# A change to a kernel

A Trainium2 kernel in Tile. Each change is traced through the code before it is run; then its result is given, and at the end why.

## The inputs

From the reference program:

~~~python
D_MODEL = 1024
BATCH = 1
SEQ = 512
DEPTH = 1
POOL_WINDOWS = (2, 4, 8, 16)
POOL_GROUPS = len(POOL_WINDOWS)
POOL_WIDTH = D_MODEL // 2
POOL_GW = POOL_WIDTH // POOL_GROUPS
N_HEADS = 16
HEAD_DIM = 64
N_KV_GROUPS = 2
HPG = N_HEADS // N_KV_GROUPS
NSA_WIDTH = N_HEADS * HEAD_DIM
KV_WIDTH = N_KV_GROUPS * HEAD_DIM
CMP_LEN = 32
CMP_STRIDE = 16
CMP_HIDDEN = 256
SEL_BLOCK = 64
N_SEL = 16
WINDOW = 512
Q_BLOCK = 64
SEL_BONUS = 1e4
NEG_INF = -1e30
ROPE_THETA = 10000.0
D_FF = 4 * D_MODEL
RMS_EPS = 1e-6
IN_SIZES = (POOL_WIDTH, NSA_WIDTH, KV_WIDTH, KV_WIDTH, KV_WIDTH, KV_WIDTH, KV_WIDTH, KV_WIDTH, 3 * N_HEADS, 2 * D_MODEL)
N_IN = sum(IN_SIZES)
IN_SPLITS = tuple(int(v) for v in np.cumsum(IN_SIZES)[:-1])
kernel_name = 'hybrid_pool_nsa_gated_trunk'
_drawn_inputs = setup_inputs
def setup_inputs(seed: int = 0) -> dict:
    key = jax.random.key(seed)
    ks = jax.random.split(key, 20)
    f32 = jnp.float32
    def nrm(k, shape, fan_in):
        return jax.random.normal(k, shape, f32) * (fan_in ** -0.5)
    return {
        'x': jax.random.normal(ks[0], (BATCH, SEQ, D_MODEL), f32),
        'norm_mix': 1.0 + 0.05 * jax.random.normal(ks[1], (DEPTH, D_MODEL), f32),
        'w_in': nrm(ks[2], (DEPTH, D_MODEL, N_IN), D_MODEL),
        'w_pool': nrm(ks[3], (DEPTH, POOL_GROUPS, POOL_GW, POOL_GW), POOL_GW),
        'pool_scale': 1.0 + 0.1 * jax.random.normal(ks[4], (DEPTH, POOL_WIDTH), f32),
        'pe_k': 0.1 * jax.random.normal(ks[5], (DEPTH, CMP_LEN, HEAD_DIM), f32),
        'pe_v': 0.1 * jax.random.normal(ks[6], (DEPTH, CMP_LEN, HEAD_DIM), f32),
        'w_ck1': nrm(ks[7], (DEPTH, CMP_LEN * HEAD_DIM, CMP_HIDDEN), CMP_LEN * HEAD_DIM),
        'w_ck2': nrm(ks[8], (DEPTH, CMP_HIDDEN, HEAD_DIM), CMP_HIDDEN),
        'w_cv1': nrm(ks[9], (DEPTH, CMP_LEN * HEAD_DIM, CMP_HIDDEN), CMP_LEN * HEAD_DIM),
        'w_cv2': nrm(ks[10], (DEPTH, CMP_HIDDEN, HEAD_DIM), CMP_HIDDEN),
        'w_proj_pool': nrm(ks[11], (DEPTH, POOL_WIDTH, D_MODEL), POOL_WIDTH),
        'w_proj_nsa': nrm(ks[12], (DEPTH, NSA_WIDTH, D_MODEL), NSA_WIDTH),
        'w_out': nrm(ks[13], (DEPTH, D_MODEL, D_MODEL), D_MODEL),
        'norm_mlp': 1.0 + 0.05 * jax.random.normal(ks[14], (DEPTH, D_MODEL), f32),
        'w_ff1': nrm(ks[15], (DEPTH, D_MODEL, D_FF), D_MODEL),
        'w_ff2': nrm(ks[16], (DEPTH, D_FF, D_MODEL), D_FF),
        'norm_final': 1.0 + 0.05 * jax.random.normal(ks[17], (D_MODEL,), f32),
    }
def setup_inputs(seed=0):
    import zlib
    import numpy as np
    out = dict(_drawn_inputs(seed))
    spreads = {}
    factors = {'pe_k': 8.0, 'pe_v': 3.605}
    for name, (base, spread) in spreads.items():
        noise = np.random.default_rng([zlib.crc32(name.encode()), seed]).standard_normal(out[name].shape)
        drawn = base * np.exp(spread * noise) if base else spread * noise
        out[name] = __import__('jax').numpy.asarray(drawn.astype(out[name].dtype))
    for name, factor in factors.items():
        out[name] = (out[name] * factor).astype(out[name].dtype)
    return out
~~~

## The kernel

This version passes the check below. Parts that the changes do not touch are left out, as marked.

~~~python
from collections import deque
from contextlib import ExitStack
import numpy as np
import concourse.bacc as bacc
import concourse.bass as bass
import concourse.tile as tile
from concourse import mybir
from concourse._compat import with_exitstack
from concourse.bass_utils import run_bass_kernel_spmd
from concourse.masks import make_identity
F32 = mybir.dt.float32
FR = mybir.dt.float32r
AF = mybir.ActivationFunctionType
ALU = mybir.AluOpType
AX = mybir.AxisListType
D = 1024
S = 512
DFF = 4096
NH = 16
NPAIR = NH // 2
DH = 64
NT = S // 128
S_BANKS, T_BANKS, F_BANKS = 3, 2, 2
LAG, PLAG = 4, 2
P_BUFS, PT_BUFS = 5, 3
CMP_AT = 3
BIG = 1e30
EPS = 1e-6
C_COS, C_SIN, C_MASK, C_COSC, C_SINC, C_RC, C_VAL, C_CM = 0, 512, 1024, 1536, 1568, 1600, 1616, 1620
N_CST = 1620 + 128
# ... lines 31 to 35 left out
    def tables(pos):
        ang = (inv[p % (DH // 2)][:, None] * pos.astype(np.float32)[None, :]).astype(np.float32)
        return np.cos(ang).astype(np.float32), (np.sin(ang).astype(np.float32) * sign)
# ... lines 39 to 51 left out
def trunk(ctx: ExitStack, tc: tile.TileContext, A, out):
    nc = tc.nc
    PE, ACT, DVE, POOL = nc.tensor, nc.scalar, nc.vector, nc.gpsimd
    PSUM = bass.MemoryType.PSUM
    def pool(name, **kw):
        return tc.tile_pool(name=name, bufs=1, reuse_waits="tile", **kw)
# ... lines 58 to 61 left out
    w_pp, w_pn, w_o = A["w_proj_pool"][0], A["w_proj_nsa"][0], A["w_out"][0]
    w_f1, w_f2 = A["w_ff1"][0], A["w_ff2"][0]
    cp = ctx.enter_context(pool("const"))
    wp = ctx.enter_context(pool("weights"))
    ident = cp.tile([128, 128], F32, name="ident")
    eps_t = cp.tile([128, 1], F32, name="eps_t")
    R1 = cp.tile([128, 8, S], FR, name="R1")
    R2 = cp.tile([128, 8, S], FR, name="R2")
    MA = cp.tile([128, 8, S], F32, name="MA")
    GB = cp.tile([128, 8, S], F32, name="GB")
    GBf = GB.rearrange("p j t -> p (j t)")
    WL, LD = [], []
    RAW = 4
    def add_w(key, ap):
        WL.append((key, len(LD)))
        LD.append((ap, None))
    def cols(w, c0, n=128):
        return w[:, c0:c0 + n].rearrange("(k p) c -> p k c", p=128)
    def add_cols(key, w, c0):
        add_w(key, [(cols(w, c0), 0)])
    def add_rows(key, w, r0, c0):
        add_w(key, [(w[r0:r0 + 256, c0:c0 + 512].rearrange("(k p) c -> p k c", p=128), 0)])
    def add_key(k):
        i = int(k[-1]) if k[-1].isdigit() else None
        if k in IN_COLS:
            add_cols(k, w_in, IN_COLS[k])
        elif k[:2] in ("wk", "wv"):
            w = A["w_c" + k[1] + "1"][0]
            add_w(k, [(w[512 * i:512 * i + 512, :].rearrange("(k p) c -> p k c", p=128), 0)])
        elif k[0] == "V":
            k0, k1 = ((0, 3), (3, 6), (6, 8))[i]
            wv = w_in[k0 * 128:k1 * 128, :].rearrange("(k p) c -> p k c", p=128)
            add_w(k, [(wv[:, :, 1920:2048], 0), (wv[:, :, 2176:2352], 128)])
        elif k == "wpool":
            add_w(k, [(w_pool.rearrange("g c d -> c g d"), 0)])
        elif k[:2] == "pp":
            add_w(k, [(w_pp[:, 256 * i:256 * i + 256].rearrange("(k p) c -> p k c", p=128), 0)])
        else:
            c0 = {"u": 0, "q": 512, "ga": 2352, "gb": 3376}[k[:-1]]
            add_cols(k, w_in, c0 + 128 * i)
    IN_COLS = {"ck": 1536, "cv": 1664, "ks": 1792, "kw": 2048}
    P1 = ("ck ks u0 wk0 wk1 u1 wk2 u2 kw wk3 cv V0 V1 V2 wv0 u3 wv1 q0 wv2 wpool ga0 ga1 wv3 ga2 q1 "
          "ga3 ga4 ga5 q2 ga6 ga7 pp0 pp1 pp2 pp3").split()
    FILL2 = "gb0 q3 q4 q5 gb1 gb2 q6 gb3 q7 gb4 gb5 gb6 gb7".split()
    for k in P1 + FILL2:
        add_key(k)
    for j in range(8):
        add_cols(f"pn{j}", w_pn, 128 * j)
    for h in range(2):
        for i in range(4):
            add_rows(f"wo{h}{i}", w_o, 256 * i, 512 * h)
    GROUPS = {}
    FIRST = ("A11", "A12"), ("S1", "S3", "S2"), ("A22", "S4")
    IN_TURN = ("A11", "S2", "S3", "S1", "A12", "A22", "S4")
    def add_group(c, g):
        c0 = 1024 * c + 512 * g
        GROUPS[c, g] = {"raw": {}, "at": {}}
        for q in ("11", "21", "22", "12"):
            r0, o = 512 * (int(q[1]) - 1), c0 + 256 * (int(q[0]) - 1)
            GROUPS[c, g]["at"][q] = len(LD)
            LD.append(([(w_f1[r0:r0 + 512, o:o + 256].rearrange("(k p) c -> p k c", p=128), 0)], (c, g, q)))
    for c in range(4):
        for g in range(2):
            add_group(c, g)
        if c == 0:
            order = [(g, o) for os in FIRST[:1] for o in os for g in range(2)]
            order += [(g, o) for os in FIRST[1:] for g in range(2) for o in os]
        else:
            order = [(g, o) for g in range(2) for o in IN_TURN]
        for g, o in order:
            WL.append((f"{o}{c}{g}", (c, g, o)))
        for h in range(2):
            for i in range(4):
                add_rows(f"f2{c}{h}{i}", w_f2, 1024 * c + 256 * i, 512 * h)
    dest = {}
    raws, hls = {}, {}
    st = {"load": 0, "prep": 0, "use": 0, "kept": 0}
    spare, slots_hl = [], []
    def emit_load():
        i = st["load"]
        if i >= len(LD):
            return False
        segs, quarter = LD[i]
        a = segs[0][0].shape[1]
        b = sum(s.shape[2] for s, _ in segs)
        assert a * b <= 1024
        if quarter is None and not strassen_on() or st["kept"] < RAW:
            st["kept"] += strassen_on()
            t = wp.tile([128, 1024], F32, tag="raw", bufs=RAW, name=f"raw{i}")
        elif spare:
            t = spare.pop(0)
        else:
            return False
        st["load"] += 1
        v = t[:, :a * b].rearrange("p (a b) -> p a b", a=a)
        for s, o in segs:
            nc.sync.dma_start(v[:, :, o:o + s.shape[2]], s)
        if quarter is None:
            raws[i] = (t, a, b)
        else:
            GROUPS[quarter[:2]]["raw"][quarter[2]] = t
        return True
    def strassen_on():
        return st["load"] >= GROUPS[0, 0]["at"]["11"]
    def give_back(*tiles):
        spare.extend(tiles)
        while spare and strassen_on() and emit_load():
            pass
    part = {}
    mode = {"pool": False, "first": True}
    def slot_of(i):
        if not isinstance(WL[i][1], int) or st["kept"]:
            n = len(slots_hl)
            if n < 2:
                slots_hl.append([wp.tile([128, 1024], FR, tag=f"w{e}", bufs=2, name=f"w{e}{i}") for e in "hl"])
            else:
                slots_hl.append(slots_hl.pop(0))
            return slots_hl[-1]
        return [wp.tile([128, 1024], FR, tag=f"w{e}", bufs=2, name=f"w{e}{i}") for e in "hl"]
    def group_steps(i):
        c, g, o = WL[i][1]
        G = GROUPS[c, g]
        while len(G["raw"]) < 4:
            assert emit_load()
        r = G["raw"]
        sm = GBf[:, 1024 + 1024 * g:2048 + 1024 * g]
        src = {"A11": r["11"], "A12": r["12"], "A22": r["22"], "S1": sm, "S2": r["11"], "S3": r["21"], "S4": r["12"]}[o]
        h, l = slot_of(i)
        ACT.activation(h, src, AF.Copy)
        yield
        DVE.tensor_tensor(l, src, h.bitcast(F32), op=ALU.subtract)
        if o == "A11":
            yield
            DVE.tensor_tensor(sm, r["21"], r["22"], op=ALU.add)
            yield
            DVE.tensor_tensor(r["21"], r["11"], r["21"], op=ALU.subtract)
            yield
            DVE.tensor_tensor(r["11"], sm, r["11"], op=ALU.subtract)
        elif o == "A12":
            yield
            DVE.tensor_tensor(r["12"], r["12"], r["11"], op=ALU.subtract)
        G["done"] = G.get("done", "") + o
        dead = {"S3": "21", "A22": "22", "S4": "12"}.get(o)
        if o in ("A12", "S2") and "A12" in G["done"] and "S2" in G["done"]:
            dead = "11"
        hls[i] = tuple(x.rearrange("p (a b) -> p a b", a=4) for x in (h, l))
        if dead:
            give_back(r[dead])
    def emit_prep_half():
        i = st["prep"]
        if i >= len(WL):
            return
        if not isinstance(WL[i][1], int):
            if "gen" not in part:
                part["gen"] = group_steps(i)
            if next(part["gen"], True):
                part.clear()
                st["prep"] += 1
            return
        at = WL[i][1]
        if "h" not in part:
            while st["load"] <= at:
                assert emit_load()
            if WL[i][0] in dest:
                h, l = dest[WL[i][0]][:2]
            else:
                h, l = slot_of(i)
            part.update(h=h, l=l, half=0)
        h, l = part["h"], part["l"]
        t, a, b = raws[at]
        n = a * b
        cut = (a // 2) * b
        sl = slice(0, cut) if part["half"] == 0 else slice(cut, n)
        if sl.stop > sl.start:
            if mode["first"]:
                POOL.tensor_scalar(h[:, sl], t[:, sl], 1.0, 1.0, op0=ALU.mult, op1=ALU.mult)
            else:
                ACT.activation(h[:, sl], t[:, sl], AF.Copy)
            eng = POOL if mode["first"] or part["half"] and mode["pool"] else DVE
            eng.tensor_tensor(l[:, sl], t[:, sl], h[:, sl].bitcast(F32), op=ALU.subtract)
        if part["half"] == 0:
            part["half"] = 1
            return
        part.clear()
        st["prep"] += 1
        raws.pop(at)
        if st["load"] > RAW + GROUPS[0, 0]["at"]["11"]:
            give_back(t)
        else:
            emit_load()
            if st["kept"] == RAW:
                give_back()
        hls[i] = (h[:, :n].rearrange("p (a b) -> p a b", a=a), l[:, :n].rearrange("p (a b) -> p a b", a=a))
    def ahead():
        i = st["prep"]
        if i >= len(WL) or i > st["use"] + 3:
            return
        if st["kept"] and WL[i][0] not in dest:
            if sum(WL[j][0] not in dest for j in range(st["use"] - 1, i)) < max(2, len(slots_hl)):
                emit_prep_half()
            return
        place = dest.get(WL[i][0], (None, None, "ring"))[2]
        if any(dest.get(WL[j][0], (None, None, "ring"))[2] == place for j in range(st["use"], i)):
            return
        emit_prep_half()
    def use(key):
        i = st["use"]
        st["use"] += 1
        assert WL[i][0] == key, (WL[i][0], key)
        while st["prep"] <= i:
            emit_prep_half()
        return hls.pop(i)
    def mms(ps, prods, first=True, last=True):
        n = len(prods)
        for j, (a, b) in enumerate(prods):
            PE.matmul(ps, a, b, start=first and j == 0, stop=last and j == n - 1, skip_group_check=True)
    def split_products(aH, aL, bH, bL):
        return [(aH, bH), (aH, bL), (aL, bH)]
    def pieces(ps, prods, k=4):
        n = len(prods)
        step = (n + k - 1) // k
        for s in range(0, n, step):
            e = min(n, s + step)
            mms(ps, prods[s:e], first=s == 0, last=e == n)
            ahead()
            yield
    side = deque()
    def step_side():
        for _ in range(len(side)):
            g = side.popleft()
            try:
                next(g)
                side.append(g)
            except StopIteration:
                pass
    def drain_side():
        while side:
            step_side()
    def run(gen):
        for _ in gen:
            step_side()
    hT = (R1, R2)
    f_banks = [2]
    def fm_products(wH, wL, xT, sub=0, nk=8, tok=slice(0, S)):
        prods = []
        for k in range(nk):
            prods += split_products(wH[:, k, 128 * sub:128 * sub + 128], wL[:, k, 128 * sub:128 * sub + 128],
                                    xT[0][:, k, tok], xT[1][:, k, tok])
        return prods
    def fm_halves(keys, psp, posts, tag, xT):
        ws, ps = [], []
        for h in range(2):
            tok = slice(256 * h, 256 * h + 256)
            for i, k in enumerate(keys):
                if h == 0:
                    ws.append(use(k))
                    ps.append(psp.tile([128, S], F32, tag=tag[0], bufs=tag[1], name="psF"))
                prods = fm_products(ws[i][0], ws[i][1], xT, tok=tok)
                for j, (a, b) in enumerate(prods):
                    PE.matmul(ps[i][:, tok], a, b, start=h == 0 and j == 0, stop=h == 1 and j == len(prods) - 1,
                              skip_group_check=True)
                    if j % 12 == 11:
                        ahead()
                        step_side()
                if h == 1:
                    r = posts[i](ps[i])
                    if r is not None:
                        side.append(r)
                yield
    def fm(key, psp, post, xT=hT, sub=0, nk=8):
        wH, wL = use(key) if isinstance(key, str) else key
        ps = psp.tile([128, S], F32, tag="F", bufs=f_banks[0], name="psF")
        yield from pieces(ps, fm_products(wH, wL, xT, sub, nk))
        r = post(ps)
        if r is not None:
            next(r)
            side.append(r)
    def bcast(v, n):
        return bass.AP(tensor=v.tensor, offset=v.offset, ap=[[0, 128], [1, n]])
    POOL.memset(eps_t, EPS)
    tick = cp.tile([128, 1], F32, name="tick")
    ACT.activation(tick, eps_t, AF.Sqrt)
    op = ctx.enter_context(pool("op"))
    oT = op.tile([128, 8, S], F32, name="oT")
    oTf = oT.rearrange("p j t -> p (j t)")
    at = ExitStack()
    ap = at.enter_context(pool("att"))
    cst = ap.tile([128, N_CST], F32, name="cst")
    KH = [ap.tile([128, 4, 2, 128], FR, name=f"KH{g}") for g in range(2)]
    KL = [ap.tile([128, 4, 2, 128], FR, name=f"KL{g}") for g in range(2)]
    VV = ap.tile([128, 4, 2, 2, 128], FR, name="VV")
    GT = ap.tile([128, NT, 48], F32, name="GT")
    KC = [ap.tile([128, 64], FR, name=f"KC{g}") for g in range(2)]
    VC = [[ap.tile([128, 128], FR, name=f"VC{g}{o}") for o in range(2)] for g in range(2)]
    PC = ap.tile([128, NT, 2, 64], FR, name="PC")
# ... lines 357 to 362 left out
    grow = p0.tile([1, D], F32, name="grow")
    ones = p0.tile([1, 128], F32, name="ones")
    gB = p0.tile([128, D], F32, name="gB0")
    xt = [p0.tile([128, D], F32, name=f"x{i}") for i in range(NT)]
# ... lines 367 to 382 left out
    identR = cp.tile([128, 128], FR, name="identR")
    DVE.tensor_copy(identR, ident)
    POOL.memset(ones, 1.0)
    psg = [ps1.tile([128, 512], F32, tag="M", bufs=2, name="psM") for _ in range(2)]
    for h in range(2):
        PE.matmul(psg[h], ones, grow[:, 512 * h:512 * h + 512], start=True, stop=True)
        DVE.tensor_copy(gB[:, 512 * h:512 * h + 512], psg[h])
    rr = [p0.tile([128, 3], F32, name=f"r{i}") for i in range(NT)]
    trs = {}
    def sums0(i):
        junk = p0.tile([128, D], F32, tag="junk", bufs=1, name="junk")
        ACT.activation(junk, xt[i], AF.Square, accum_out=rr[i][:, 0:1])
        ACT.activation(rr[i][:, 1:2], rr[i][:, 0:1], AF.Sqrt, bias=eps_t, scale=1.0 / D)
        DVE.reciprocal(rr[i][:, 2:3], rr[i][:, 1:2])
        for h in range(2):
            c = slice(512 * h, 512 * h + 512)
            DVE.scalar_tensor_tensor(xt[i][:, c], xt[i][:, c], rr[i][:, 2:3], gB[:, c], op0=ALU.mult, op1=ALU.mult)
    def turn0(i):
        trs[i] = []
        for a in range(2):
            pt = ps1.tile([128, 4, 128], F32, tag="V", bufs=4, name="psTr")
            for k in range(4):
                PE.transpose(pt[:, k, :], xt[i][:, 512 * a + 128 * k:512 * a + 128 * k + 128], ident)
            trs[i].append(pt)
    def evac0(i):
        sl = slice(128 * i, 128 * i + 128)
        for a in range(2):
            ks = slice(4 * a, 4 * a + 4)
            ACT.activation(hT[0][:, ks, sl], trs[i][a], AF.Copy)
            DVE.tensor_tensor(hT[1][:, ks, sl], trs[i][a], hT[0][:, ks, sl].bitcast(F32), op=ALU.subtract)
    sums0(0)
    sums0(1)
# ... lines 415 to 436 left out
    for r in VC:
        for v in r:
            POOL.memset(v.bitcast(F32), 0.0)
    scored = {"pairs": 0, "rope": 0}
    last_exp = []
    def rope(ps, scale, done, after=0):
        assert not scored["rope"]
        scored["rope"] = 1
        xr = ap.tile([128, S], F32, tag="rx", bufs=1, name="rx")
        sw = ap.tile([128, S], F32, tag="rs", bufs=1, name="rs")
        ACT.activation(xr, ps, AF.Copy, scale=scale)
        for b in range(4):
            a = b ^ 1
            nc.sync.dma_start(sw[32 * b:32 * b + 32, :], xr[32 * a:32 * a + 32, :])
        yield
        eng = POOL if mode["pool"] else DVE
        hs = [slice(0, S // 2), slice(S // 2, S)]
        for c in hs:
# ... lines 455 to 460 left out
        for c in hs:
            yield
            DVE.tensor_tensor(xr[:, c], xr[:, c], sw[:, c], op=ALU.add)
        while scored["pairs"] < after:
            yield
        for _ in done(xr):
            yield
        scored["rope"] = 0
    def k_done(br):
        def done(k):
            for g in range(2):
                r = [slice(64 * h, 64 * h + 64) for h in range(2)]
                src = k[r[g], :].rearrange("p (a b) -> p a b", a=4)
                for h in range(2):
                    ACT.activation(KH[g][r[h], :, br, :], src, AF.Copy)
                yield
                DVE.tensor_tensor(KL[g][r[g], :, br, :], src, KH[g][r[g], :, br, :].bitcast(F32), op=ALU.subtract)
                yield
                ACT.activation(KL[g][r[1 - g], :, br, :], KL[g][r[g], :, br, :].bitcast(F32), AF.Copy)
        return done
    Q = {}
    def q_done(p):
        def done(q):
            t = ap.tile([128, 2, S], FR, tag="Q", bufs=3, name="Q")
            ACT.activation(t[0:64, 0, :], q[0:64, :], AF.Copy)
            ACT.activation(t[64:128, 1, :], q[64:128, :], AF.Copy)
            yield
            DVE.tensor_tensor(t[64:128, 0, :], q[0:64, :], t[0:64, 0, :].bitcast(F32), op=ALU.subtract)
            yield
            DVE.tensor_tensor(t[0:64, 1, :], q[64:128, :], t[64:128, 1, :].bitcast(F32), op=ALU.subtract)
            Q[p] = t
        return done
    with ExitStack() as c1:
        p1 = c1.enter_context(pool("p1"))
        w2d = p1.tile([128, 2, 2, 128], F32, name="w2d")
# ... lines 496 to 500 left out
        pec = p1.tile([128, 36], F32, name="pec")
        wkt = [p1.tile([128, 1024], FR, name=f"wkt{e}") for e in range(2)]
# ... lines 503 to 505 left out
        def cmp_first(kv):
            def post(ps):
# ... lines 508 to 519 left out
                t = p1.tile([128, 16, 128], FR, tag="cA", bufs=1, name="cA")
# ... lines 521 to 526 left out
        def cmp_mlp1(kv, i):
            if i == 0:
                cps[kv] = ps1.tile([128, 256], F32, tag="V", bufs=4, name="psC1")
# ... lines 530 to 540 left out
        def cmp_rest(kv, ps):
# ... lines 542 to 562 left out
            pt = ps1.tile([128, 2, 64], F32, tag="M", bufs=2, name="psM")
            for i in range(2):
                PE.transpose(pt[:, i, :], b[:, 128 * i:128 * i + 128], ident[0:64, 0:64])
            gt = p1.tile([128, 2, 64], F32, tag="cg", bufs=2, name="cg")
# ... lines 567 to 569 left out
            pm = ps1.tile([128, 2, 64], F32, tag="M", bufs=2, name="psM")
            if kv == "k":
# ... lines 572 to 576 left out
                kk = p1.tile([128, 2, 64], F32, name="kk")
# ... lines 578 to 599 left out
        wpl = [p1.tile([128, 4, 128], FR, name=f"wpl{e}") for e in range(2)]
# ... lines 601 to 603 left out
        yd = [p1.tile([128, 4, S], FR, name=f"yd{e}") for e in range(2)]
# ... lines 605 to 631 left out
        def project_v():
            psv = [ps1.tile([128, 304], F32, tag="V", bufs=4, name=f"psV{i}") for i in range(NT)]
# ... lines 634 to 652 left out
        def pool_out(g):
            ps = ps1.tile([128, S], F32, tag="F", bufs=2, name="psF")
            mms(ps, split_products(wpl[0][:, g, :], wpl[1][:, g, :], yd[0][:, g, :], yd[1][:, g, :]))
            sc = pec[:, 32 + g:33 + g]
            ACT.activation(yd[0][:, g, :], ps, AF.Copy, scale=sc)
            DVE.scalar_tensor_tensor(yd[1][:, g, :], ps, sc, yd[0][:, g, :].bitcast(F32), op0=ALU.mult,
                                     op1=ALU.subtract)
        first_posts += [cmp_first("k"), lambda ps: rope(ps, -0.125, k_done(0))]
        next(first)
        pr = ps1.tile([128, 36], F32, tag="F", bufs=2, name="psF")
# ... lines 663 to 683 left out
                def post(ps, j=i):
                    ACT.activation(MA[:, j, :], ps, AF.Sigmoid)
# ... lines 686 to 691 left out
                    def post(ps, jj=2 * i + e):
                        DVE.tensor_tensor(MA[:, jj, :], ps, MA[:, jj, :], op=ALU.mult)
# ... lines 694 to 696 left out
    OT = hT
    def merge(j, ps):
        DVE.tensor_tensor(GB[:, j, :], ps, GB[:, j, :], op=ALU.mult)
        DVE.tensor_tensor(GB[:, j, :], GB[:, j, :], MA[:, j, :], op=ALU.add)
    with ExitStack() as c2:
        p2 = c2.enter_context(pool("p2"))
        ps2 = c2.enter_context(pool("ps2", space=PSUM))
        def fill2():
# ... lines 705 to 711 left out
                    def post(ps, i=i):
                        ACT.activation(GB[:, i, :], ps, AF.Copy)
# ... lines 714 to 716 left out
            early[0] = use("pn0") + (ps2.tile([128, S], F32, tag="F", bufs=F_BANKS, name="psF"),)
# ... lines 718 to 726 left out
        def split_ready():
            while free and ready:
                p, half = ready.pop(0)
                c = slice(256 * half, 256 * half + 256)
                ACT.activation(OT[0][:, p, c], oT[:, p, c], AF.Copy)
                DVE.tensor_tensor(OT[1][:, p, c], oT[:, p, c], OT[0][:, p, c].bitcast(F32), op=ALU.subtract)
                split.add((p, half))
        def proj_k(w, k):
            mms(w[2], split_products(w[0][:, k, :], w[1][:, k, :], OT[0][:, k, :], OT[1][:, k, :]),
                first=k == 0, last=k == 7)
# ... lines 737 to 740 left out
        def fill(n=1):
            for _ in range(n):
                if next(filler, True):
                    return False
                fdone[0] += 1
            return True
        PTc = {}
        def cmp_scores(p):
            g = p // 4
            ps = ps2.tile([128, NT, 2, 64], F32, tag="S", bufs=S_BANKS, name="psC")
# ... lines 751 to 754 left out
            w = p2.tile([128, NT, 2, 64], F32, tag="cw", bufs=1, name="cw")
            s8 = p2.tile([128, 3, 8], F32, tag="c8", bufs=1, name="c8")
# ... lines 757 to 782 left out
            pt = ps2.tile([128, S], F32, tag="T", bufs=T_BANKS, name="psT")
# ... lines 784 to 786 left out
            t = p2.tile([128, S], FR, tag="pc", bufs=1, name="pc")
            ACT.activation(t, pt, AF.Copy)
            PTc[p] = t
        slots = []
# ... lines 791 to 798 left out
        live = {}
        PT = {}
        O = {}
        def score_pe(i):
# ... lines 803 to 805 left out
            ps = ps2.tile([128, S], F32, tag="S", bufs=S_BANKS, name="psS")
# ... lines 807 to 814 left out
        def blocks(i):
            p, half, br, qb, h = slots[i]
            nb = qb + 1
            if half == 0:
                return [(b, 128 * nb * b, nb) for b in range(2)]
            return [(br, 0, nb)]
        def smax(i):
            p, half, br, qb, h = slots[i]
            ps = live[i]
            sm = p2.tile([128, 3, 2], F32, tag="sm", bufs=6, name="sm")
            P = p2.tile([128, S], F32, tag="P", bufs=P_BUFS, name="P")
            for e, (b, o, nb) in enumerate(blocks(i)):
# ... lines 827 to 832 left out
                DVE.tensor_tensor_reduce(out=P[:, o:o + n].rearrange("p (a c) -> p a c", c=128), in0=s, in1=m,
                                         scale=1.0, scalar=3e38, op0=ALU.add, op1=ALU.min,
                                         accum_out=sm[:, 0, e:e + 1])
            live[i] = (ps, sm, P)
        def expo(i):
            p, half, br, qb, h = slots[i]
            ps, sm, P = live[i]
            for e, (b, o, nb) in enumerate(blocks(i)):
                c = P[:, o:o + 128 * nb]
                last_exp[:] = [ACT.activation(c, c, AF.Exp, bias=sm[:, 0, e:e + 1], scale=-1.0,
                                              accum_out=sm[:, 1, e:e + 1])]
        def weight(i):
            p, half, br, qb, h = slots[i]
            ps, sm, P = live[i]
            head = 2 * p + h
            bl = blocks(i)
            nb_ = len(bl)
            c = 3 * head + 1 + bl[0][0]
            DVE.reciprocal(sm[:, 2, 0:nb_], sm[:, 1, 0:nb_])
            for e, (b, o, nb) in enumerate(bl):
                n = 128 * nb
                POOL.tensor_scalar(P[:, o:o + n], P[:, o:o + n], sm[:, 2, e:e + 1], GT[:, qb, c + e:c + e + 1],
                                   op0=ALU.mult, op1=ALU.mult)
        def pt_tile(i):
            p, half, br, qb, h = slots[i]
            key = (p, br, qb)
            if key not in PT:
                PT[key] = [p2.tile([128, 4, 2, 128], FR, tag=f"PT{e}", bufs=PT_BUFS, name="PT") for e in range(2)]
            return PT[key]
        def turn_pe(i):
            p, half, br, qb, h = slots[i]
            ps, sm, P = live[i]
            n = sum(b[2] for b in blocks(i))
            pt = ps2.tile([128, S], F32, tag="T", bufs=T_BANKS, name="psT")
            for j in range(n):
                PE.transpose(pt[:, 128 * j:128 * j + 128], P[:, 128 * j:128 * j + 128], ident)
            live[i] = (pt, n)
        def turn_views(i):
            h = slots[i][4]
            pt, n = live[i]
            tH, tL = pt_tile(i)
            return pt[:, 0:128 * n].rearrange("p (a c) -> p a c", c=128), tH[:, 0:n, h, :], tL[:, 0:n, h, :]
        def turn_hi(i):
            src, dH, dL = turn_views(i)
            ACT.activation(dH, src, AF.Copy)
        def turn_lo(i):
            src, dH, dL = turn_views(i)
            DVE.tensor_tensor(dL, src, dH.bitcast(F32), op=ALU.subtract)
            live.pop(i)
        def pv(i):
            p, half, br, qb, h = slots[i]
            g = p // 4
            if (p, half) not in O:
                O[p, half] = [ps2.tile([128, 2, 2, 128], F32, tag="O", bufs=1, name="psO"), 2 if half == 0 else 4]
# ... lines 887 to 893 left out
            tH, tL = PT.pop((p, br, qb))
            kbs = [(b, k) for b in ((0, 1) if br is None else (br,)) for k in range(qb + 1)]
            for j, (b, k) in enumerate(kbs):
                for t in (tH, tL):
                    PE.matmul(ps[:, qb % 2, :, :], VV[:, k, b, g, :], t[:, j, :, :], start=False,
                              stop=last and j == len(kbs) - 1 and t is tL, skip_group_check=True)
            return last
        def o_evac(p, half):
            ps = O.pop((p, half))[0]
            t = p2.tile([64, 2, 2, 128], F32, tag="ot", bufs=1, name="ot")
            ACT.activation(t, ps[64:128], AF.Copy)
            for h in range(2):
                DVE.tensor_tensor(oT[64 * h:64 * h + 64, p, 256 * half:256 * half + 256].rearrange(
                    "p (q c) -> p q c", q=2), ps[0:64, :, h, :], t[:, :, h, :], op=ALU.add)
            ready.append((p, half))
            split_ready()
        side.append(cmp_scores(0))
        while 0 not in PTc:
            fill()
            step_side()
# ... lines 914 to 916 left out
        after = deque()
        score_pe(0)
        for i in range(n + LAG + PLAG):
            if i < n:
                p = slots[i][0]
                if i % 12 == 3 and p + 1 < NPAIR:
                    while p + 1 not in Q:
                        fill()
                        step_side()
                if i % 12 == CMP_AT and p + 1 < NPAIR:
                    side.append(cmp_scores(p + 1))
            if i + 1 < n:
                score_pe(i + 1)
# ... lines 930 to 942 left out
            want = done0 + (total - done0) * (i + 1) // (n + LAG + PLAG)
            while fdone[0] < want and fill():
                pass
            if i < 5:
                fill()
            j = t - PLAG
            if 0 <= j < n and j % 2 == 1 and pv(j):
                o_evac(*slots[j][0:2])
        for _ in filler:
            pass
        drain_side()
        early[1] = use("pn1") + (ps2.tile([128, S], F32, tag="F", bufs=F_BANKS, name="psF"),)
# ... lines 955 to 964 left out
        merge(1, early[1][2])
    at.close()
    give_back(*(oTf[:, 1024 * i:1024 * i + 1024] for i in range(4)))
    p3 = ctx.enter_context(pool("p3"))
    ps3 = ctx.enter_context(pool("ps3", space=PSUM))
    X1 = [p3.tile([128, D], F32, name=f"x1_{t}") for t in range(NT)]
    gB = p3.tile([128, D], F32, name="gB1")
    sq = p3.tile([128, NT, 8], F32, name="sq")
# ... lines 973 to 975 left out
    def bank():
        return ps3.tile([128, S], F32, tag="B", bufs=8, name="psB")
    def fm3(key, post, xT):
        wH, wL = use(key)
        ps = bank()
        for _ in pieces(ps, fm_products(wH, wL, xT)):
            step_side()
        post(ps)
    def tm3(key, half, aT, post):
        ps = [bank() for _ in range(NT)]
        for i in range(4):
            wH, wL = use(f"{key}{half}{i}")
            for t in range(NT):
                sl = slice(128 * t, 128 * t + 128)
                prods = []
                for k in range(2):
                    prods += split_products(aT[0][:, 2 * i + k, sl], aT[1][:, 2 * i + k, sl], wH[:, k, :], wL[:, k, :])
                mms(ps[t], prods, first=i == 0, last=i == 3)
                ahead()
# ... lines 995 to 997 left out
    def tm3_resident(key, half, aT, post, parts=None):
        ws = [use(f"{key}{half}{i}") for i in range(4)]
        for t in range(NT):
            sl = slice(128 * t, 128 * t + 128)
            n = 256 if parts and t == NT - 1 else 512
            for c in range(0, 512, n):
                ps = bank()[:, 0:n]
                prods = []
                for k in range(8):
                    wH, wL = ws[k // 2]
                    prods += split_products(aT[0][:, k, sl], aT[1][:, k, sl], wH[:, k % 2, c:c + n],
                                            wL[:, k % 2, c:c + n])
                for _ in pieces(ps, prods):
                    step_side()
                if n == 512:
                    post(t, ps)
                else:
                    parts(c, ps)
    def keep(keys, tiles):
        for i, k in enumerate(keys):
            dest[k] = [t.rearrange("p k c -> p (k c)")[:, 1024 * i:1024 * i + 1024] for t in tiles] + [k]
    p4 = ctx.enter_context(pool("p4"))
    MAf = MA.rearrange("p j t -> p (j t)")
    def quarter(f, i):
        return f[:, 1024 * i:1024 * i + 1024].rearrange("p (k t) -> p k t", k=4)
    XQ = {b: quarter(MAf, i) for i, b in enumerate(("11", "12", "21", "22"))}
    XT = quarter(GBf, 0)
    turned = [0]
    Rf = [R.rearrange("p j t -> p (j t)") for R in (R1, R2)]
    XB = {b: [quarter(f, i) for f in Rf] for i, b in enumerate(("11", "21", "22", "T1"))}
    def add_x(t, h, ps):
        DVE.tensor_tensor(X1[t][:, 512 * h:512 * h + 512], ps, X1[t][:, 512 * h:512 * h + 512], op=ALU.add)
    def square_sum(t, h):
        junk = p4.tile([128, 512], F32, tag="junk", bufs=1, name="junk")
        ACT.activation(junk, X1[t][:, 512 * h:512 * h + 512], AF.Square, accum_out=sq[:, t, h:h + 1])
        if h == 0:
            DVE.tensor_scalar(sq[:, t, 2:3], sq[:, t, 0:1], 1.0 / D, EPS, op0=ALU.mult, op1=ALU.add)
    def normed(t, out_t):
        ACT.activation(sq[:, t, 3:4], sq[:, t, 1:2], AF.Sqrt, bias=sq[:, t, 2:3], scale=1.0 / D)
        DVE.reciprocal(sq[:, t, 4:5], sq[:, t, 3:4])
        for h in range(2):
            c = slice(512 * h, 512 * h + 512)
            DVE.scalar_tensor_tensor(out_t[:, c], X1[t][:, c], sq[:, t, 4:5], gB[:, c], op0=ALU.mult, op1=ALU.mult)
    with ExitStack() as c3:
        q3 = c3.enter_context(pool("q3"))
        mT = (q3.tile([128, 8, S], FR, name="mH"), q3.tile([128, 8, S], FR, name="mL"))
        W1 = (q3.tile([128, 8, S], FR, name="W1H"), q3.tile([128, 8, S], FR, name="W1L"))
        keep([f"wo1{i}" for i in range(4)], W1)
        ACT.activation(tick, GB[:, 7, 0:1], AF.Sqrt)
        def split_m(j):
            ACT.activation(mT[0][:, j, :], GB[:, j, :], AF.Copy)
            DVE.tensor_tensor(mT[1][:, j, :], GB[:, j, :], mT[0][:, j, :].bitcast(F32), op=ALU.subtract)
        split_m(0)
        split_m(1)
        for j in range(2, 8):
            def post(ps, j=j):
                merge(j, ps)
                split_m(j)
            fm3(f"pn{j}", post, OT)
        def post0(t, ps):
            add_x(t, 0, ps)
            square_sum(t, 0)
        tm3("wo", 0, mT, post0)
        def to_fm(t):
            xs = q3.tile([128, D], F32, tag="xs", bufs=1, name="xs")
# ... lines 1063 to 1065 left out
            for _ in range(5):
                yield
            th, sl = t // 2, slice(128 * (t % 2), 128 * (t % 2) + 128)
            for a in range(2):
                pt = bank()
                for k in range(4):
                    PE.transpose(pt[:, 128 * k:128 * k + 128], xs[:, 512 * a + 128 * k:512 * a + 128 * k + 128], ident)
                src = pt[:, :].rearrange("p (k c) -> p k c", k=4)
                b = f"{a + 1}{th + 1}"
                if b != "12":
                    ACT.activation(XB[b][0][:, :, sl], src, AF.Copy)
                ACT.activation(XQ[b][:, :, sl], src, AF.Copy)
                if b != "12":
                    DVE.tensor_tensor(XB[b][1][:, :, sl], src, XB[b][0][:, :, sl].bitcast(F32), op=ALU.subtract)
                yield
            if th == 0:
                return
            for o, d, x, y in (("T1", XT, XQ["12"], XQ["11"]), ("T3", XQ["12"], XQ["22"], XQ["12"]),
                               ("T2", XQ["11"], XQ["22"], XT), ("T4", XQ["21"], XQ["21"], XQ["11"])):
                DVE.tensor_tensor(d[:, :, sl], x[:, :, sl], y[:, :, sl], op=ALU.subtract)
                ACT.activation(XB[o][0][:, :, sl], d[:, :, sl], AF.Copy)
                yield
                DVE.tensor_tensor(XB[o][1][:, :, sl], d[:, :, sl], XB[o][0][:, :, sl].bitcast(F32), op=ALU.subtract)
            turned[0] += t == 3
        PS1 = {}
        def post1(t, ps):
            PS1[t] = ps
            g = to_fm(t)
            next(g)
            side.append(g)
        tm3_resident("wo", 1, mT, post1)
    a4 = ctx.enter_context(pool("a4"))
    for b in ("T2", "T3", "T4"):
        XB[b] = [a4.tile([128, 4, 256], FR, name=f"x{b}{e}") for e in "HL"]
    slots_hl.insert(0, [a4.tile([128, 1024], FR, name=f"w3{e}") for e in "hl"])
    def pair(f, i):
        return f[:, 512 * i:512 * i + 512]
    def product(ps, key, x, first):
        w, n = use(key), 0
        for f in range(2):
            for k in range(4):
                for u, v in ((0, 0), (0, 1), (1, 0)):
                    PE.matmul(ps[:, 256 * f:256 * f + 256], w[u][:, k, 128 * f:128 * f + 128], XB[x][v][:, k, :],
                              start=first and n == 0, stop=n == 23, skip_group_check=True)
                    n += 1
                    if n % 6 == 0:
                        ahead()
                        step_side()
    class Group:
        def __init__(self, c, g, aT):
            self.c, self.g, self.aT = c, g, aT
            self.s = pair(GBf, 6 + g)
            self.u2, self.u3, self.c21 = pair(MAf, 6 + g), pair(MAf, g), pair(MAf, 2 + g)
            self.ps, self.done = {}, set()
        def pe(self, o):
            key = f"{o}{self.c}{self.g}"
            while o in self.NEEDS and self.NEEDS[o] not in self.done:
                step_side()
            if not self.done:
                side.append(self.main())
            if o in self.X:
                name, x = self.X[o]
                self.ps[name] = bank()
                product(self.ps[name], key, x, True)
            else:
                name, x, f, th = self.Y[o]
                product(self.ps[name], key, x, False)
                side.append(self.last(name, f, th))
            self.done.add(o)
        NEEDS = {"A12": "s", "A22": "u3", "S4": "u2"}
        X = {"A11": ("a", "11"), "S2": ("b", "T2"), "S3": ("c", "T3"), "S1": ("d", "T1")}
        Y = {"A12": ("a", "21", 0, 0), "A22": ("c", "T4", 1, 0), "S4": ("d", "22", 0, 1)}
        def main(self):
            while "A11" not in self.done:
                yield
            ACT.activation(self.s, self.ps["a"], AF.Copy)
            self.done.add("s")
            while "S2" not in self.done:
                yield
            yield
            DVE.tensor_tensor(self.u2, self.ps["b"], self.s, op=ALU.add)
            while "S3" not in self.done:
                yield
            yield
            DVE.tensor_tensor(self.u3, self.ps["c"], self.u2, op=ALU.add)
            self.done.add("u3")
            while "S1" not in self.done:
                yield
            yield
            DVE.tensor_tensor(self.u3, self.ps["d"], self.u3, op=ALU.add)
            self.done.add("u2")
            yield from self.act(self.u3, 1, 1)
        def last(self, name, f, th):
            yield
            if name == "a":
                yield from self.act(self.ps["a"], f, th)
                return
            to = {"c": self.c21, "d": self.u2}[name]
            DVE.tensor_tensor(to, self.ps[name], self.u2, op=ALU.add)
            yield from self.act(to, f, th)
        def act(self, src, f, th):
            yield
            r = p4.tile([128, 512], F32, tag="r", bufs=2, name="r")
            ACT.activation(r, src, AF.Relu)
            ACT.activation(r, r, AF.Square)
            hi, lo = (x[:, 4 * self.g + 2 * f:4 * self.g + 2 * f + 2, 256 * th:256 * th + 256] for x in self.aT)
            r = r.rearrange("p (f t) -> p f t", f=2)
            ACT.activation(hi, r, AF.Copy)
            yield
            yield
            DVE.tensor_tensor(lo, r, hi.bitcast(F32), op=ALU.subtract)
    mode["pool"] = False
    for c in range(4):
        aT = [a4.tile([128, 8, S], FR, tag=f"a{e}", bufs=1, name="aT") for e in range(2)]
        gs = [Group(c, g, aT) for g in range(2)]
        if c == 0:
            for o in FIRST[0]:
                for g in gs:
                    g.pe(o)
            while not turned[0]:
                step_side()
            nc.sync.dma_start(gB, bcast(A["norm_final"], D))
            for os in FIRST[1:]:
                for g in gs:
                    for o in os:
                        g.pe(o)
        else:
            for g in gs:
                for o in IN_TURN:
                    g.pe(o)
        drain_side()
        if c < 3:
            for h in range(2):
                tm3(f"f2{c}", h, aT, lambda t, ps, h=h: add_x(t, h, ps))
        else:
            def post0(t, ps):
                add_x(t, 0, ps)
                square_sum(t, 0)
            def post1(t, ps):
                add_x(t, 1, ps)
                square_sum(t, 1)
                o = MA[:, 2 * t:2 * t + 2, :].rearrange("p j c -> p (j c)")
                normed(t, o)
                nc.sync.dma_start(out_d[128 * t:128 * t + 128, :], o)
            last = NT - 1
            o = MA[:, 2 * last:2 * last + 2, :].rearrange("p j c -> p (j c)")
            def parts(c, ps):
                x = X1[last][:, 512 + c:768 + c]
                DVE.tensor_tensor(x, ps, x, op=ALU.add)
                junk = p4.tile([128, 512], F32, tag="junk", bufs=1, name="junk")
                ACT.activation(junk[:, 0:256], x, AF.Square, accum_out=sq[:, last, 1:2])
                if c == 0:
                    POOL.tensor_tensor(o[:, 0:512], X1[last][:, 0:512], gB[:, 0:512], op=ALU.mult)
                    DVE.tensor_scalar(sq[:, last, 2:3], sq[:, last, 1:2], 1.0 / D, sq[:, last, 2:3], op0=ALU.mult,
                                      op1=ALU.add)
                    return
                ACT.activation(sq[:, last, 3:4], sq[:, last, 1:2], AF.Sqrt, bias=sq[:, last, 2:3], scale=1.0 / D)
                DVE.reciprocal(sq[:, last, 4:5], sq[:, last, 3:4])
                ACT.activation(o[:, 0:512], o[:, 0:512], AF.Copy, scale=sq[:, last, 4:5])
                DVE.scalar_tensor_tensor(o[:, 512:], X1[last][:, 512:], sq[:, last, 4:5], gB[:, 512:], op0=ALU.mult,
                                         op1=ALU.mult)
# ... lines 1227 to 1231 left out
NAMES = ["x", "norm_mix", "w_in", "w_pool", "pool_scale", "pe_k", "pe_v", "w_ck1", "w_ck2", "w_cv1", "w_cv2",
         "w_proj_pool", "w_proj_nsa", "w_out", "norm_mlp", "w_ff1", "w_ff2", "norm_final"]
def kernel(**inputs):
    arrays = {n: np.ascontiguousarray(np.asarray(inputs[n])) for n in NAMES}
    arrays["cst"] = shape_constants()
    nc = bacc.Bacc("TRN2", target_bir_lowering=False, num_devices=1)
    A = {n: nc.dram_tensor(n, v.shape, mybir.dt.from_np(v.dtype), kind="ExternalInput").ap()
         for n, v in arrays.items()}
    out = nc.dram_tensor("out_0_dram", (1, S, D), F32, kind="ExternalOutput").ap()
    with tile.TileContext(nc) as tc:
        trunk(tc, A, out)
    nc.compile()
    r = run_bass_kernel_spmd(nc, [arrays], core_ids=[0])
    return r.results[0]["out_0_dram"]
~~~

## The check

Each version is built for the chip and then run in the instruction-level simulator with its race detector on. The run must end, and the outputs must be finite and agree with the reference within bounds. A version can fail by a data race, a semaphore race, a deadlock, NaN or inf, wrong values, a read of memory that it has not written, or a refusal by the build. The simulator fills memory that was never written with NaN and refuses most reads of bytes that still belong to an earlier tile. Tile gives a tile its slot at its first write; tiles of one tag take their slots in the order in which the code first writes them, while other ready work may be reordered; a deadlock over slots is found when the kernel is built.

## Change 1, to the kernel above

~~~diff
--- before.py
+++ after.py
@@ -112,14 +112,15 @@
             add_rows(f"wo{h}{i}", w_o, 256 * i, 512 * h)
     GROUPS = {}
     FIRST = ("A11", "A12"), ("S1", "S3", "S2"), ("A22", "S4")
-    IN_TURN = ("A11", "S2", "S3", "S1", "A12", "A22", "S4")
+    IN_TURN = ("A11", "S1", "S3", "S2", "A12", "A22", "S4")
     def add_group(c, g):
         c0 = 1024 * c + 512 * g
-        GROUPS[c, g] = {"raw": {}, "at": {}}
-        for q in ("11", "21", "22", "12"):
+        GROUPS[c, g] = {"raw": {}, "at": {}, "of": {}, "summed": ""}
+        for q in ("21", "11", "12", "22"):
             r0, o = 512 * (int(q[1]) - 1), c0 + 256 * (int(q[0]) - 1)
             GROUPS[c, g]["at"][q] = len(LD)
-            LD.append(([(w_f1[r0:r0 + 512, o:o + 256].rearrange("(k p) c -> p k c", p=128), 0)], (c, g, q)))
+            GROUPS[c, g]["of"][q] = w_f1[r0:r0 + 512, o:o + 256].rearrange("(k p) c -> p k c", p=128)
+            LD.append(([(GROUPS[c, g]["of"][q], 0)], (c, g, q)))
     for c in range(4):
         for g in range(2):
             add_group(c, g)
@@ -178,35 +179,35 @@
                 slots_hl.append(slots_hl.pop(0))
             return slots_hl[-1]
         return [wp.tile([128, 1024], FR, tag=f"w{e}", bufs=2, name=f"w{e}{i}") for e in "hl"]
+    def add_onto(c, g, to, q):
+        G = GROUPS[c, g]
+        POOL.dma_start(G["raw"][to].rearrange("p (k c) -> p k c", k=4), G["of"][q], accum_op=ALU.add)
+    def first_sum(c, g):
+        if (c, g) in GROUPS and "21" in GROUPS[c, g]["raw"] and not GROUPS[c, g]["summed"]:
+            GROUPS[c, g]["summed"] = "S1"
+            add_onto(c, g, "21", "22")
     def group_steps(i):
         c, g, o = WL[i][1]
         G = GROUPS[c, g]
         while len(G["raw"]) < 4:
             assert emit_load()
         r = G["raw"]
-        sm = GBf[:, 1024 + 1024 * g:2048 + 1024 * g]
-        src = {"A11": r["11"], "A12": r["12"], "A22": r["22"], "S1": sm, "S2": r["11"], "S3": r["21"], "S4": r["12"]}[o]
+        first_sum(c, g)
+        q = {"A11": "11", "S3": "11", "A12": "12", "A22": "22"}.get(o, "21")
+        src = r[q]
         h, l = slot_of(i)
         ACT.activation(h, src, AF.Copy)
         yield
         DVE.tensor_tensor(l, src, h.bitcast(F32), op=ALU.subtract)
-        if o == "A11":
-            yield
-            DVE.tensor_tensor(sm, r["21"], r["22"], op=ALU.add)
-            yield
-            DVE.tensor_tensor(r["21"], r["11"], r["21"], op=ALU.subtract)
-            yield
-            DVE.tensor_tensor(r["11"], sm, r["11"], op=ALU.subtract)
-        elif o == "A12":
-            yield
-            DVE.tensor_tensor(r["12"], r["12"], r["11"], op=ALU.subtract)
-        G["done"] = G.get("done", "") + o
-        dead = {"S3": "21", "A22": "22", "S4": "12"}.get(o)
-        if o in ("A12", "S2") and "A12" in G["done"] and "S2" in G["done"]:
-            dead = "11"
         hls[i] = tuple(x.rearrange("p (a b) -> p a b", a=4) for x in (h, l))
-        if dead:
-            give_back(r[dead])
+        more = {"A11": ("11", "21"), "S1": ("21", "11"), "S2": ("21", "12")}.get(o)
+        if more:
+            yield
+            add_onto(c, g, *more)
+        else:
+            give_back(src)
+        if o == "A22":
+            first_sum(c + g, 1 - g)
     def emit_prep_half():
         i = st["prep"]
         if i >= len(WL):
@@ -245,6 +246,8 @@
         part.clear()
         st["prep"] += 1
         raws.pop(at)
+        if WL[i][0][:2] == "f2" and WL[i][0][3:] == "12":
+            first_sum(int(WL[i][0][2]) + 1, 0)
         if st["load"] > RAW + GROUPS[0, 0]["at"]["11"]:
             give_back(t)
         else:
@@ -1080,9 +1083,9 @@
                 yield
             if th == 0:
                 return
-            for o, d, x, y in (("T1", XT, XQ["12"], XQ["11"]), ("T3", XQ["12"], XQ["22"], XQ["12"]),
-                               ("T2", XQ["11"], XQ["22"], XT), ("T4", XQ["21"], XQ["21"], XQ["11"])):
-                DVE.tensor_tensor(d[:, :, sl], x[:, :, sl], y[:, :, sl], op=ALU.subtract)
+            for o, d, x, y in (("T1", XT, XQ["11"], XQ["12"]), ("T3", XQ["12"], XQ["22"], XQ["12"]),
+                               ("T2", XQ["11"], XQ["22"], XT), ("T4", XQ["21"], XQ["11"], XQ["21"])):
+                DVE.tensor_tensor(d[:, :, sl], x[:, :, sl], y[:, :, sl], op=ALU.add if o == "T2" else ALU.subtract)
                 ACT.activation(XB[o][0][:, :, sl], d[:, :, sl], AF.Copy)
                 yield
                 DVE.tensor_tensor(XB[o][1][:, :, sl], d[:, :, sl], XB[o][0][:, :, sl].bitcast(F32), op=ALU.subtract)
@@ -1143,7 +1146,7 @@
             while "S2" not in self.done:
                 yield
             yield
-            DVE.tensor_tensor(self.u2, self.ps["b"], self.s, op=ALU.add)
+            DVE.tensor_tensor(self.u2, self.s, self.ps["b"], op=ALU.subtract)
             while "S3" not in self.done:
                 yield
             yield
@@ -1166,7 +1169,7 @@
         def act(self, src, f, th):
             yield
             r = p4.tile([128, 512], F32, tag="r", bufs=2, name="r")
-            ACT.activation(r, src, AF.Relu)
+            ACT.activation(r, src, AF.Relu, scale=-1.0 if f else 1.0)
             ACT.activation(r, r, AF.Square)
             hi, lo = (x[:, 4 * self.g + 2 * f:4 * self.g + 2 * f + 2, 256 * th:256 * th + 256] for x in self.aT)
             r = r.rearrange("p (f t) -> p f t", f=2)
~~~

### Trace

1. The hunks in order.
 - `IN_TURN`: S1 and S2 swap places.
 - `add_group`: quarters load as 21, 11, 12, 22; new keys `"of"` (DRAM views) and `"summed"`.
 - `add_onto`, `first_sum`: accumulating DMAs issued on POOL into raw tiles.
 - `group_steps`: the DVE sums and the `sm` region of GB go; sources, sums and `give_back` are redone.
 - `emit_prep_half`: `first_sum` after `f2{c}12`.
 - `to_fm`: signs of T1, T2, T4. `main`: u2 is now `s - ps["b"]`. `act`: Relu with scale -1 for f=1.

2. Algebra. Old: S1=A21+A22, S3=A11-A21, S2=S1-A11, S4=A12-S2. New raw contents: tile 21 gets A22 (S1'=A21+A22), tile 11 gets A21 after A11 (S3'=A11+A21), tile 21 gets A11 after S1 (S2'=A11+A21+A22), then A12 after S2 (S4'=sum of all four). This is the old scheme with A21 and A22 negated: S1=-S1', S2=-S2', S3=S3', S4=A12+S2'. The signs must be absorbed: T1'=X11-X12 turns S1 T1 into S1' T1'; T2=X22+T1' is unchanged; P6=-S2' T2, so u2=s-ps b; T4'=T2-X21 absorbs the sign of A22. Rows f=1 come out negated, and `scale=-1.0 if f else 1.0` restores them. S4 and A12 feed f=0, with sign +. The values agree.

3. The T updates in place: T1 reads XQ11 and XQ12 before T3 overwrites XQ12, and T2 overwrites XQ11 after T1. T4 is `XQ["11"] - XQ["21"]`, where XQ11 already holds T2. Closed by the tuple's order.

4. Legality of the accumulate. `POOL.dma_start(..., accum_op=ALU.add)`: the Trainium skill's DMA page ties accumulation to SWDGE, issued from GpSimd, and both sides are F32 [128,4,256], so there is no cast. That page also warns that an accumulate beside another access of the same bytes loses writes unless semaphores separate them. Each accumulate writes a Tile-tracked raw tile whose load was traced earlier; Tile's RAW/WAR/WAW edges order it against that load and against the ACT and DVE reads of the tile.

5. Double additions or missing ones? `first_sum` is guarded by `summed` and by `"21" in raw`. A22 of (0,0) calls `first_sum(0,1)`, already done in `group_steps`; A22 of (c,1) calls (c+1,0), and (4,0) fails `(c, g) in GROUPS`. Closed.

6. Give-backs: S3 returns tile 11, A12 tile 12, A22 tile 22, S4 tile 21; A11, S1 and S2 return none. Four per group, once each.

7. The load order has one more reader: `strassen_on()` is `st["load"] >= GROUPS[0, 0]["at"]["11"]`. Call the LD index of the first quarter F. Before, "11" was loaded first, so at["11"]=F. Now "21" is at F and at["11"]=F+1. Does this shift the bookkeeping of the raw slots?

8. Loads by hand, old code. At i=F, `strassen_on()` is true, kept goes 0→1; F+1, F+2, F+3 bring it to 4. Four fresh tiles of tag `raw`, `bufs=RAW`=4. From F+4 on, `spare` supplies the tiles (four slices of oTf first).

9. Loads by hand, new code. At i=F, `strassen_on()` tests F >= F+1: false. `st["kept"] < RAW` is 0<4, true, so the branch is taken, `kept += False` leaves 0, and a fresh tile T0 holds quarter 21 of (0,0). F+1, F+2, F+3 are fresh T1 (11), T2 (12), T3 (22), kept=3. At i=F+4 kept=3 is still below 4, so a fifth fresh tile T4 is made, for quarter 21 of (0,1), kept=4. Five tiles now want four slots of tag `raw`.

10. Could one of T0..T3 be released before T4 is needed? They are not dropped after use: `give_back` puts them into `spare`, and a later `emit_load` writes the same tile objects again. The first returned is T2, after A12 of (0,0). By then F+5, F+6, F+7 took three of the oTf slices, one remains; `give_back` makes spare [oTf slice, T2] and its loop at once loads F+8 and F+9 into them, which are f2 weights of c=0. So T2 lives on to the split of an f2 weight. T1 (after S3), T3 (after A22) and T0 (after S4) circulate likewise, taken in FIFO order for the f2 loads of c=0 and beyond.

11. Does T4 in turn stand in front of those uses? T4's first write needs a slot, hence the release of one of T0..T3, after all of its accesses. T4's data feed S1, S2 and S4 of (0,1). WL order for c=0 is A11 g0, A11 g1, A12 g0, A12 g1, S1 S3 S2 of g0, S1 S3 S2 of g1, A22 S4 of g0, A22 S4 of g1, then f2. From then on the h/l tiles are the fixed ones in `slots_hl`, rotated; an f2 split writes a pair that earlier held a (0,1) product, so it waits for PE to have read that product. The f2 matmuls also read `aT`, which S4 of (0,1) helps to fill. So the later uses of T0..T3 wait on T4's load, and T4's load waits on their end. A cycle, independent of timing.

12. Could the left-out lines (first loads, `tm3`, `to_fm`) save it? They change when `emit_load` is called, but `load` grows by one per call that loads, and the branch at i=F depends only on `load` and kept. With `spare` already filled by oTf the first condition still wins, because `kept < RAW` is tested before `elif spare`. Closed: five fresh tiles on any call timing.

13. Other shifted use: `st["load"] > RAW + at["11"]` moves by one. Preps before the groups stay in the `emit_load` branch; after F-1 kept is 3, so the kickoff `give_back()` is skipped and the loop in `group_steps` for A11 of (0,1) makes loads F+4 to F+7. No assertion fails there, since T4 is fresh and three oTf slices cover the rest. Building reaches the scheduling step.

14. Weighing: arithmetic, accumulate ordering and give-backs close. The reordered quarters move at["11"] off the first load, giving a fifth `raw` tile over four slots whose holders are recycled past it. The cycle is met when slots are assigned, before any value is computed. The forecast is a deadlock over slots found at the build.

Verdict before the run: it deadlocks (chance of passing: 4 in 100).

### Result

The version deadlocked.

~~~text
DeadlockException: Deadlock detected!
Tile raw68_4998 (needed by I-4999, InstDMACopy from kernel.py::159) is waiting for a slot of tag 'raw' of pool 'weights' (bufs=4); all of that tag's slots are held by raw64_4907, raw65_4929, raw66_4955, raw67_4965.
If the tiles on a line above must be live at the same time, raise bufs= for their tag or give some of them another tag.
  line 1244, in kernel: with tile.TileContext(nc) as tc:
~~~

## Trying a fix

Steps 7 to 9 found this fault. F is 64, so holders raw64 to raw67 are T0 to T3 and raw68 is T4, the fifth tile at bufs=4. The threshold must name the first loaded quarter, "21". The comparison in `emit_prep_half` carries the same slip and needs the same key.

~~~diff
--- before.py
+++ after.py
@@ -164,5 +164,5 @@
         return True
     def strassen_on():
-        return st["load"] >= GROUPS[0, 0]["at"]["11"]
+        return st["load"] >= GROUPS[0, 0]["at"]["21"]
     def give_back(*tiles):
         spare.extend(tiles)
@@ -249,5 +249,5 @@
         if WL[i][0][:2] == "f2" and WL[i][0][3:] == "12":
             first_sum(int(WL[i][0][2]) + 1, 0)
-        if st["load"] > RAW + GROUPS[0, 0]["at"]["11"]:
+        if st["load"] > RAW + GROUPS[0, 0]["at"]["21"]:
             give_back(t)
         else:
~~~

Both comparisons again use 64. Loads 64 to 67 raise `kept` to 4, the kickoff `give_back()` runs after load 67, and load 68 takes an oTf slice. Eight tiles then serve the eight quarters of each c, with one return per quarter. No space is added. The remaining risk is a fault that the deadlock hid, in the accumulating DMAs or in the changed signs; a recount of both finds none. Chance of passing: 86 in 100.

The patched version passed the check.

The run confirms the count and shows no later fault in the check; the patched version was not run on a chip. The first hunk cures the fault and keeps all of the change. The try's "needs the same key" overstates the second: f2 splits start with `load` at 72 or more, above 68 and 69 alike, so that hunk restores consistency and was not tested alone. No further place shows.

## Why change 1 failed

The deciding rule comes from the code, the check's text and the message: a tag has `bufs` slots, and a tile keeps its slot until its last use, including uses after `give_back`. So `emit_load` may make no more fresh tiles than `RAW` once recycling begins. Before the change this held because quarter "11" was also the first to load, so `strassen_on()` turned true exactly there.

On a chip. The build stops while the instructions are being ordered, so no program exists and nothing reaches a chip.

The trace in hindsight. Step 9 decided it, and step 7 pointed at the moved "11".

The result agrees with step 12, that no left-out caller of `emit_load` changes the count: the fifth tile appeared. Step 11's cycle is only partly shown, because the message names the holders but not the later accesses that keep them. The patched version passes with the same signs and accumulating DMAs, so the matters of steps 2 to 6 raised no fault that the check sees.

To carry over. When a change reorders entries whose recorded index serves as a start marker, recheck each test against that index, and count by hand the fresh tiles made under the tag against its `bufs`, above all where tiles are recycled through a spare list.
